# A change to a kernel

A Trainium2 kernel in Tile for eight cores. Each change is traced through the code before it is run; then its result is given, and at the end why.

## The inputs

From the reference program:

~~~python
D_MODEL = 1024
BATCH = 1
SEQ = 1024
DEPTH = 1
CHUNK = 64
N_META = 16
META_PAD = CHUNK - N_META
A_HEADS = 6
A_DK = 64
A_DV = 64
A_WIDTH = A_HEADS * A_DV
B_HEADS = 6
B_HEADDIM = 64
B_WIDTH = B_HEADS * B_HEADDIM
B_GROUPS = 2
B_DSTATE = 128
B_CONV = 4
B_CONV_DIM = B_WIDTH + 2 * B_GROUPS * B_DSTATE
C_GROUPS = 16
C_GROUP_CH = 16
C_WIDTH = C_GROUPS * C_GROUP_CH
C_STATE = 64
D_MIX = A_WIDTH + B_WIDTH + C_WIDTH
D_FF = 4 * D_MODEL
SPLITS = (A_WIDTH, A_WIDTH, A_WIDTH, A_WIDTH, B_WIDTH, B_CONV_DIM, B_HEADS, C_WIDTH)
D_IN = sum(SPLITS)
ALPHA = (2 * DEPTH) ** 0.25
BETA = (8 * DEPTH) ** -0.25
LN_EPS = 1e-5
RMS_EPS = 1e-6
S5_MAX_RE = -1e-4
kernel_name = 'hybrid_hgrn2_ssd_s5_deepnorm'
_first_inputs = setup_float32
_narrow_inputs = setup_float32
~~~

The reference program's inputs, by name, type and shape, before any split over the cores:

~~~text
x: bfloat16 [1, 1024, 1024]
meta_tokens: bfloat16 [16, 1024]
w_in: bfloat16 [1, 1024, 3078]
hgrn_lb_logits: bfloat16 [1, 384]
hgrn_norm_w: bfloat16 [1, 64]
m2_conv_w: bfloat16 [1, 4, 896]
m2_conv_b: bfloat16 [1, 896]
m2_dt_bias: bfloat16 [1, 6]
m2_a_log: bfloat16 [1, 6]
m2_d: bfloat16 [1, 6]
m2_norm_w: bfloat16 [1, 384]
s5_a_re: bfloat16 [1, 16, 64]
s5_a_im: bfloat16 [1, 16, 64]
s5_log_dt: bfloat16 [1, 16]
s5_b_re: bfloat16 [1, 16, 64, 16]
s5_b_im: bfloat16 [1, 16, 64, 16]
s5_c_re: bfloat16 [1, 16, 16, 64]
s5_c_im: bfloat16 [1, 16, 16, 64]
s5_d: bfloat16 [1, 256]
s5_glu_w: bfloat16 [1, 256, 256]
s5_glu_b: bfloat16 [1, 256]
w_out: bfloat16 [1, 1024, 1024]
ln1_g: bfloat16 [1, 1024]
ln1_b: bfloat16 [1, 1024]
w_mlp_in: bfloat16 [1, 1024, 4096]
w_mlp_out: bfloat16 [1, 4096, 1024]
ln2_g: bfloat16 [1, 1024]
ln2_b: bfloat16 [1, 1024]
~~~

## The kernel

This version passes the check below. Parts that the changes do not touch are left out, as marked.

~~~python
import math
import numpy as np
import ml_dtypes
import concourse.bass as bass
from concourse import mybir
AF = mybir.ActivationFunctionType
OP = mybir.AluOpType
AX = mybir.AxisListType
BF = mybir.dt.bfloat16
F32 = mybir.dt.float32
ALPHA = 2.0 ** 0.25
SH = ("core_a", "core_b", "hbm")
SYNC = lambda: mybir.DependencyInfo(mybir.DependencyClass.Sync, mybir.DependencyReason.DATA)
def input_shard_spec():
    return {
        "s5_a_re": (None, SH, None),
        "s5_a_im": (None, SH, None),
        "s5_log_dt": (None, SH),
        "s5_b_re": (None, SH, None, None),
        "s5_b_im": (None, SH, None, None),
        "s5_c_re": (None, SH, None, None),
        "s5_c_im": (None, SH, None, None),
        "s5_d": (None, SH),
    }
def _const_bf():
    a = np.zeros((128, 8, 128), np.float32)
    i = np.arange(128)
    s, t = i[:, None], i[None, :]
    for l in range(5):
        h = 1 << l
        a[:, l] = (s // (2 * h) == t // (2 * h)) & (s % (2 * h) < h) & (t % (2 * h) >= h)
    a[:, 5] = s == t
    a[:, 6] = s <= t
    a[:, 7] = s > t
    return a.reshape(128, 1024).astype(ml_dtypes.bfloat16)
def _rank_table():
    t = np.zeros((8, 17), np.float32)
    for r in range(8):
        t[r, 0] = r == 0
        t[r, 1:9] = np.arange(8) < r
        t[r, 9:17] = 1.0 - t[r, 1:9]
    return t
def _iota_row():
    row = np.concatenate([np.arange(9), 8.0 * np.arange(130)])
    p, c = np.arange(128)[:, None], np.arange(32)[None, :]
    return np.concatenate([np.tile(row, (128, 1)), p // 64 == c // 16], axis=1).astype(np.float32)
def kernel(tc, ins, outs):
    nc = tc.nc
    V, A, T, G, SP = nc.vector, nc.scalar, nc.tensor, nc.gpsimd, nc.sync
    GRP = [list(range(8))]
    id_d = nc.inline_tensor(np.eye(128).astype(ml_dtypes.bfloat16), name="id_d")
    cbf_d = nc.inline_tensor(_const_bf(), name="cbf_d")
    rk_d = nc.inline_tensor(_rank_table(), name="rk_d")
    io_d = nc.inline_tensor(_iota_row(), name="io_d")
    with tc.sbuf_pool(name="sb", bufs=1) as sb, tc.sbuf_pool(name="wr", bufs=9) as wr, \
            tc.psum_pool(name="ps", bufs=1) as pp:
        TAG = dict(agr="tA9", hid="tA9", dg="tB8", lnr="tB8", sw="tC9", lh="tC9", xp="t2a", u4="u4", hn="t2a", mt="t2b", h1T="t2b",
                   xo="t2c", fo="t2c", um="t2d", yT="t2d", s5m5="s5m1", s5m6="s5m2", s5m7="s5m3", s5m8="s5m4",
                   osq="tst", yb="gs", yy="hT", n2="hT", y2="xb", osq2="fP", gl="s5args", gl2="trig", zse="lt", ydz="c32", sc6="tA",
                   z1="s5m1", z2="s5m2", zy="s5m3", oa="sq_")
        def st(shape, dt, name):
            return sb.tile(shape, dt, name=name, tag=TAG.get(name, name))
        def pt(shape, dt, tag, bufs):
            return pp.tile(shape, dt, name="ps_" + tag, tag=tag, bufs=bufs)
        def small(shape, dt, name, src, eng=None):
            t = st(shape, dt, name)
            (eng or SP).dma_start(out=t[:], in_=src)
            return t
        win = ins["w_in"][0].rearrange("(k p) c -> p k c", p=128)
        last = []
        def wload(src, cols, nk, split, depth=2):
            t = wr.tile([128, nk, cols], BF, name="w", tag="w")
            step = nk // split
            for i in range(split):
                d = SP.dma_start(out=t[:, i * step:(i + 1) * step, :], in_=src[:, i * step:(i + 1) * step, :])
                if len(last) >= depth:
                    tc.add_manual_dep(d.ins, last[-depth].ins.name, SYNC(), reason="throttle")
                last.append(d)
                if spacing[0]:
                    next_small()
            return t
        wo_v = ins["w_out"][0].rearrange("(k p) c -> p k c", p=128)
        w1_v = ins["w_mlp_in"][0].rearrange("(k p) c -> p k c", p=128)
        w2_v = ins["w_mlp_out"][0].rearrange("(k p) c -> p k c", p=128)
        w_o, w1, w2 = [], [], []
        jobs = [(w_o, wo_v[:, 4 * i:4 * i + 4, :], 1024, 4) for i in range(2)]
        jobs += [(w1, w1_v[:, :, 512 * i:512 * i + 512], 512, 8) for i in range(8)]
        jobs += [(w2, w2_v[:, 4 * i:4 * i + 4, :], 1024, 4) for i in range(8)]
        gate_op = []
        def prefetch(n):
            for _ in range(n):
                if jobs:
                    if len(jobs) <= 16 and not gate_op:
                        held[0] += 1
                        continue
                    dst, src, cols, nk = jobs.pop(0)
                    n0 = len(last)
                    dst.append(wload(src, cols, nk, 4, 3))
                    if gate_op and len(gate_op) == 1:
                        for d in last[n0:n0 + 3]:
                            tc.add_manual_dep(d.ins, gate_op[0].name, SYNC(), reason="exchange first")
                        gate_op.append(None)
                    while held[0] and gate_op:
                        held[0] -= 1
                        prefetch(1)
        held = [0]
        def sp(dst, src):
            SP.dma_start(out=dst, in_=src)
        A.preload_act_table_set("natural_log_exp_and_others")
        pid = A.partition_id()
        xo = st([128, 1024], BF, "xo")
        xp = st([16, 1024], BF, "xp")
        rk = st([128, 17], F32, "rk")
        x2 = ins["x"][0]
        A.dma_start(out=xp[:], in_=x2[bass.ds(((pid * 128) + 1008) % 1024, 16), :])
        A.dma_start(out=xo[:], in_=x2[bass.ds(pid * 128, 128), :])
        A.dma_start(out=rk[:], in_=rk_d[bass.ds(pid, 1), :].partition_broadcast(128))
        ldt_b = st([128, 1], BF, "ldt_b")
        for g in range(2):
            G.dma_start(out=ldt_b[g * 64:(g + 1) * 64, :], in_=ins["s5_log_dt"][0:1, g:g + 1].partition_broadcast(64))
        are_b = small([128, 1], BF, "are_b", ins["s5_a_re"][0].rearrange("g (n o) -> (g n) o", o=1), G)
        aim_b = small([128, 1], BF, "aim_b", ins["s5_a_im"][0].rearrange("g (n o) -> (g n) o", o=1), G)
        iot = small([128, 171], F32, "iot", io_d[:, :], G)
        ident = st([128, 128], BF, "ident")[:]
        mt = st([16, 1024], BF, "mt")
        cw = st([35, 128], BF, "cw")
        b6 = st([128, 2, 6], BF, "b6")
        b16 = st([128, 2, 16], BF, "b16")
        c16 = st([32, 2, 64], BF, "c16")
        s5d = st([32, 1], BF, "s5d")
        d3 = st([128, 3], BF, "d3")
        cbf = st([128, 1024], BF, "cbf")
        nwa = st([128, 64], BF, "nwa")
        nwb = st([128, 384], BF, "nwb")
        gluw = st([32, 8, 256], BF, "gluw")
        glub = st([128, 256], BF, "glub")
        ln8 = st([16, 128], BF, "ln8")
        d3s = ins["m2_d"][0:1, :].rearrange("o (m e) -> o m e", e=2)
        smalls = [
            (mt[:], ins["meta_tokens"][:, :]),
            (cw[0:28, :], ins["m2_conv_w"][0].rearrange("j (m p) -> (j m) p", p=128)),
            (cw[28:35, :], ins["m2_conv_b"][0].rearrange("(m p) -> m p", p=128)),
            (b6[:, 0, :], ins["m2_dt_bias"][0:1, :].partition_broadcast(128)),
            (b6[:, 1, :], ins["m2_a_log"][0:1, :].partition_broadcast(128)),
            (cbf[:], cbf_d[:, :]),
            (b16[:, 0, :], ins["s5_b_re"][0].rearrange("g n c -> (g n) c")),
            (b16[:, 1, :], ins["s5_b_im"][0].rearrange("g n c -> (g n) c")),
            (c16[:, 0, :], ins["s5_c_re"][0].rearrange("g c n -> (g c) n")),
            (c16[:, 1, :], ins["s5_c_im"][0].rearrange("g c n -> (g c) n")),
            (s5d[:], ins["s5_d"][0].rearrange("(c o) -> c o", o=1)),
            (d3[0:64, :], d3s[:, :, 0].partition_broadcast(64)),
            (d3[64:128, :], d3s[:, :, 1].partition_broadcast(64)),
            (nwa[:], ins["hgrn_norm_w"][0:1, :].partition_broadcast(128)),
            (nwb[:], ins["m2_norm_w"][0:1, :].partition_broadcast(128)),
            (gluw[:], ins["s5_glu_w"][0].rearrange("(r c) o -> c r o", c=32)),
            (glub[:], ins["s5_glu_b"][0:1, :].partition_broadcast(128)),
            (ln8[0:8, :], ins["ln1_g"][0].rearrange("(k p) -> k p", p=128)),
            (ln8[8:16, :], ins["ln1_b"][0].rearrange("(k p) -> k p", p=128)),
        ]
        def next_small():
            if smalls:
                sp(*smalls.pop(0))
        spacing = [False]
        w_f = wload(win[:, :, 384:768], 384, 8, 2)
        sp(ident, id_d[:, :])
        next_small()
        next_small()
        spacing[0] = True
        w_q = wload(win[:, :, 0:384], 384, 8, 2)
        w_u = wload(win[:, :, 2816:3078], 262, 8, 2)
        w_x0 = wload(win[:, :, 1920:2368], 448, 8, 2)
        w_x1 = wload(win[:, :, 2368:2816], 448, 8, 2)
        w_i = wload(win[:, :, 768:1152], 384, 8, 2)
        w_g = wload(win[:, :, 1152:1536], 384, 8, 2)
        w_z = wload(win[:, :, 1536:1920], 384, 8, 2)
        prefetch(1)
        eps = st([128, 2], F32, "eps")
        c32 = st([128, 3, 128], F32, "c32")
        tri32, up32, one32 = c32[:, 0, :], c32[:, 1, :], c32[:, 2, :]
        trib = cbf[:, 768:896]
        flag = rk[:, 0:1]
        nflag = st([128, 1], F32, "nflag")
        um = st([32, 8, 144], BF, "um")
        ur = st([32, 8, 144], BF, "ur")
        yg = st([128, 8, 32], BF, "yg")
        yr = st([128, 8, 32], BF, "yr")
        agm = st([128, 594], BF, "agm")
        agr = st([128, 8, 594], BF, "agr")
        fr = [st([128, 8, 512], BF, f"fr{i}")[:] for i in range(2)]
        h64 = lambda ap: ap.rearrange("p (h c) -> p h c", c=64)
        b64 = lambda ap, p=128: ap.unsqueeze(2).to_broadcast([p, 6, 64])
        q3 = lambda t: t[:].rearrange("p (a b) -> p a b", a=3)
        with tc.collective(replica_groups=GRP, sems=5,
                           shared_outs=[ur[:], yr[:], agr[:], fr[0], fr[1]]) as cc:
            ET = mybir.EngineType
            order = tc.manual_schedule(engines={ET.PE, ET.DVE, ET.Activation, ET.Pool})
            order.__enter__()
            def weave(a, b):
                n, m, j = len(a), len(b), 0
                for i in range(n):
                    a[i]()
                    while j < m and j * n <= (i + 1) * m - n:
                        b[j]()
                        j += 1
                for i in range(j, m):
                    b[i]()
            Sx = st([128, 432], F32, "Sx")
            shi = st([128, 6, 128], BF, "shi")
            kt = st([128, 2, 8, 32], BF, "kt")
            zero = st([128, 384], BF, "zero")
            xb = st([128, 7, 147], BF, "xb")
            xd = st([128, 2, 6], F32, "xd")
            V.memset(eps[:, 0:1], 1e-6)
            V.memset(eps[:, 1:2], 1e-5)
            V.memset(c32[:, 2, :], 1.0)
            V.memset(xd[:], 0.0)
            V.memset(Sx[:], 1.0)
            V.memset(xb[:, :, 0:3], 0.0)
            V.memset(zero[:], 0.0)
            V.memset(shi[:], 0.0)
            V.memset(kt[:], 0.0)
            sc = st([128, 24], F32, "s5sc")
            A.activation(sc[:, 2:3], ldt_b[:], AF.Exp)
            hT = st([128, 8, 144], BF, "hT")
            pxo = [pt([128, 4, 128], BF, "a", 2) for _ in range(2)]
            for k in range(8):
                T.transpose(pxo[k // 4][:, k % 4, :], xo[:, k * 128:(k + 1) * 128], ident)
            pxp = pt([128, 2, 8, 16], BF, "b", 2)
            for k in range(8):
                T.transpose(pxp[:, 0, k, :], xp[:, k * 128:(k + 1) * 128], ident[0:16, 0:16])
                T.transpose(pxp[:, 1, k, :], mt[:, k * 128:(k + 1) * 128], ident[0:16, 0:16])
            A.copy(hT[:, 0:4, 16:144], pxo[0][:])
            V.tensor_copy(hT[:, 4:8, 16:144], pxo[1][:])
            V.tensor_scalar(nflag[:], flag, -1.0, 1.0, OP.mult, OP.add)
            tmpm = st([128, 8, 16], F32, "tmpm")
            V.tensor_scalar(tmpm[:], pxp[:, 1], flag, None, OP.mult)
            V.scalar_tensor_tensor(hT[:, :, 0:16], pxp[:, 0], nflag[:], tmpm[:], OP.mult, OP.add)
            pcw = pt([128, 35], BF, "b", 2)
            T.transpose(pcw[:], cw[:], ident[0:35, 0:35])
            cwT = st([128, 35], F32, "cwT")
            V.tensor_copy(cwT[:], pcw[:])
            A.preload_act_table_set("sigmoid_and_others")
            dg = st([128, 28, 128], BF, "dg")
            dorder = [j * 7 + m for m in range(7) for j in range(4)]
            dgop = lambda e, i: (lambda: e.tensor_scalar(dg[:, i, :], ident, cwT[:, i:i + 1], None, OP.mult))
            for i in dorder[16:28]:
                dgop(G, i)()
            MAGIC = 12582912.0
            C1 = 6.28125
            C2 = float(np.float32(2 * math.pi - 6.28125))
            C3 = 2 * math.pi - 6.28125 - C2
            PI = 3.1415925
            kk = st([128, 140], F32, "s5kk")
            trig = st([128, 2, 139], F32, "trig")
            mag = st([128, 9], F32, "mag")
            ea = st([128, 6], F32, "ea")
            args = st([128, 2, 139], F32, "s5args")
            def reduce_(x, k):
                return [lambda: V.tensor_scalar(k, x, 1.0 / (2 * math.pi), MAGIC, OP.mult, OP.add),
                        lambda: V.tensor_scalar(k, k, -MAGIC, None, OP.add),
                        lambda: V.scalar_tensor_tensor(x, k, -C1, x, OP.mult, OP.add),
                        lambda: V.scalar_tensor_tensor(x, k, -C2, x, OP.mult, OP.add),
                        lambda: V.scalar_tensor_tensor(x, k, -C3, x, OP.mult, OP.add)]
            s5a = [lambda: V.tensor_copy(sc[:, 0:1], are_b[:]),
                   lambda: V.tensor_copy(sc[:, 1:2], aim_b[:]),
                   lambda: V.tensor_scalar(sc[:, 0:1], sc[:, 0:1], -1e-4, None, OP.min),
                   lambda: V.tensor_tensor(sc[:, 4:5], sc[:, 1:2], sc[:, 2:3], OP.mult),
                   lambda: V.tensor_tensor(sc[:, 3:4], sc[:, 0:1], sc[:, 2:3], OP.mult)]
            s5a += reduce_(sc[:, 4:5], kk[:, 0:1])
            s5a += [lambda: V.tensor_scalar(args[:, 0, :], iot[:, 0:139], sc[:, 4:5], None, OP.mult)]
            s5a2 = reduce_(args[:, 0, :], kk[:, 0:139])
            s5a2 += [lambda: V.tensor_scalar(args[:, 0, :], args[:, 0, :], PI, -PI, OP.min, OP.max),
                     lambda: V.scalar_tensor_tensor(args[:, 1, :], args[:, 0, :], -1.0, args[:, 0, :], OP.mult, OP.min),
                     lambda: V.tensor_scalar(args[:, 1, :], args[:, 1, :], math.pi / 2, None, OP.add)]
            weave([dgop(V, i) for i in dorder[0:16]], s5a)
            def projT(w, c0, n):
                p = pt([128, n, 144], F32, "a", 2)
                for m in range(n):
                    for k in range(8):
                        T.matmul(p[:, m, :], w[:, k, c0 + m * 128:c0 + (m + 1) * 128], hT[:, k, :],
                                 start=(k == 0), stop=(k == 7))
                return p
            fP = st([128, 432], F32, "fP")
            kb = st([128, 432], BF, "kb")
            qv = st([128, 432], BF, "qv")
            sq_ = st([128, 432], F32, "sq_")
            flat = lambda p: p[:].rearrange("p a b -> p (a b)")
            pf = projT(w_f, 0, 3)
            A.activation(fP[:], flat(pf), AF.Sigmoid)
            A.activation(kb[:], flat(pf), AF.Sigmoid, scale=-1.0)
            pq = projT(w_q, 0, 3)
            A.activation(sq_[:], flat(pq), AF.Sigmoid)
            prefetch(2)
            A.preload_act_table_set("natural_log_exp_and_others")
            b632 = st([128, 2, 6], F32, "b632")
            V.tensor_copy(b632[:], b6[:])
            pdt = pt([128, 2, 6], F32, "b", 2)
            for k in range(8):
                T.matmul(pdt[:, 0, :], hT[:, k, 16:144], w_u[:, k, 0:6], start=(k == 0), stop=(k == 7))
            for k in range(8):
                T.matmul(pdt[0:16, 1, :], hT[:, k, 0:16], w_u[:, k, 0:6], start=(k == 0), stop=(k == 7))
            pu = pt([128, 2, 144], F32, "c", 2)
            for m in range(2):
                for k in range(8):
                    T.matmul(pu[:, m, :], w_u[:, k, 6 + m * 128:134 + m * 128], hT[:, k, :], start=(k == 0), stop=(k == 7))
            prefetch(1)
            G.tensor_copy(c32[:, 0:2, :], cbf[:, 768:1024].rearrange("p (a b) -> p a b", a=2))
            X = [st([128, 432], BF, f"X{l}") for l in range(7)]
            def view(t, l):
                h = 1 << l
                if l <= 3:
                    v = t[:].rearrange("p (n two h) -> p n two h", two=2, h=h)
                    return (lambda e: v[:, :, e, :]), (lambda e: v[:, :, e, h - 1:h].to_broadcast([128, 432 // (2 * h), h]))
                v = t[:].rearrange("p (a b) -> p a b", a=3)[:, :, 16:144].rearrange("p a (n two h) -> p a n two h", two=2, h=h)
                n = 128 // (2 * h)
                if n == 1:
                    return (lambda e: v[:, :, 0, e, :]), (lambda e: v[:, :, 0, e, h - 1:h].to_broadcast([128, 3, h]))
                return (lambda e: v[:, :, :, e, :]), (lambda e: v[:, :, :, e, h - 1:h].to_broadcast([128, 3, n, h]))
            def level(l):
                Pv, Pb = view(fP, l)
                Sv, _ = view(Sx, l)
                Xv, _ = view(X[l], l)
                qq, _ = view(qv, l)
                kk_, _ = view(kb, l)
                return [lambda: V.tensor_tensor(Xv(0), kk_(0), Sv(0), OP.mult),
                        lambda: V.tensor_tensor(Sv(0), Sv(0), Pb(1), OP.mult),
                        lambda: V.tensor_tensor(Xv(1), qq(1), Pv(1), OP.mult),
                        lambda: V.tensor_tensor(Pv(1), Pv(1), Pb(0), OP.mult)]
            xa = st([128, 2, 6], F32, "xa")
            xe = st([128, 2, 6], F32, "xe")
            dtt = st([128, 2, 6], F32, "dtt")
            dA = st([128, 2, 6], F32, "dA")
            tA = st([128, 6, 128], F32, "tA")
            lv0 = level(0)
            for op in lv0[:2]:
                op()
            V.tensor_tensor(xd[:, 0, :], pdt[:, 0, :], b632[:, 0, :], OP.add)
            V.tensor_tensor(xd[0:16, 1, :], pdt[0:16, 1, :], b632[0:16, 0, :], OP.add)
            V.scalar_tensor_tensor(xa[:], xd[:], -1.0, xd[:], OP.mult, OP.min)
            A.activation(xe[:], xa[:], AF.Exp)
            A.activation(xe[:], xe[:], AF.Ln, bias=1.0)
            A.activation(ea[:], b632[:, 1, :], AF.Exp)
            A.activation(mag[:], iot[:, 0:9], AF.Exp, scale=sc[:, 3:4])
            for m in range(2):
                for s4 in range(4):
                    A.copy(um[:, 4 * m + s4, :], pu[32 * s4:32 * s4 + 32, m, :])
            i0 = cc.remote_dma_broadcast_einops(ur[:], um[:], remote_sem=cc.sems[0], rearrange="R p S f -> S p R f")
            cc.wait_inc(cc.sems[0], i0, acquire=[ur[:]])
            V.tensor_tensor(qv[:], flat(pq), sq_[:], OP.mult)
            weave(lv0[2:] + level(1), s5a2)
            for op in level(2):
                op()
            V.scalar_tensor_tensor(dtt[:], xd[:], 0.0, xe[:], OP.max, OP.add)
            V.scalar_tensor_tensor(dA[:], dtt[:], -1.0, ea[:].unsqueeze(1).to_broadcast([128, 2, 6]), OP.mult, OP.mult)
            xc = st([128, 7, 144], BF, "xc")
            wcol = [(w_x0, 0), (w_x0, 128), (w_x0, 256), None, (w_x1, 64), (w_x1, 192), (w_x1, 320)]
            lt = st([128, 6, 128], BF, "lt")
            GR = ((0, 1, 2), (3, 4, 5), (6,))
            def xproj(grp):
                p = pt([128, 3, 144], F32, "a", 2)
                for i, m in enumerate(grp):
                    if m == 3:
                        for half, (w, c0) in enumerate(((w_x0, 384), (w_x1, 0))):
                            for k in range(8):
# ... lines 365 to 370 left out
                A.copy(xb[:, grp[0]:grp[0] + len(grp), 3:147], p[:, 0:len(grp), :])
            def conv(grp):
                pcv = pt([128, 3, 144], F32, "b", 2)
                for i, m in enumerate(grp):
                    for j in range(4):
                        T.matmul(pcv[:, i, :], dg[:, j * 7 + m, :], xb[:, m, j:j + 144], start=(j == 0), stop=(j == 3))
                for i, m in enumerate(grp):
                    A.activation(xc[:, m, :], pcv[:, i, :], AF.Silu, bias=cwT[:, 28 + m:29 + m])
            for h in range(6):
                G.tensor_scalar(tA[:, h, :], tri32, dA[:, 0, h:h + 1], None, OP.mult)
            xproj(GR[0])
            xproj(GR[1])
# ... lines 383 to 397 left out
            V.tensor_tensor(ecp[:], ecp[:], dtt[0:16, 1, :], OP.mult)
            V.tensor_scalar(ecp[:], ecp[:], flag[0:16, :], None, OP.mult)
            DD = st([128, 9], F32, "DD")
            V.tensor_copy(DD[:, 3:9], ecs[:, 2, :])
# ... lines 402 to 417 left out
            for m in range(3):
                G.tensor_scalar(dgd[:, m, :], ident, d33[:, m:m + 1], None, OP.mult)
            d32 = st([32, 1], F32, "d32")
            G.tensor_copy(d32[:], s5d[:])
            drep = st([32, 4, 32], BF, "drep")
            G.tensor_scalar(drep[:], ident[0:32, 0:32].unsqueeze(1).to_broadcast([32, 4, 32]), d32[:], None, OP.mult)
            crw = craw[:].rearrange("p i g n -> p i (g n)")
            c32t = st([128, 2, 32], F32, "c32t")
            nr, den, t0, t1, sre, sim = (sc[:, i:i + 1] for i in (5, 6, 7, 10, 8, 9))
            lre, lim, bim_ = sc[:, 0:1], sc[:, 1:2], pw[:, 1, 1:2]
            s5b = [lambda: V.tensor_tensor(t0, lre, lre, OP.mult),
# ... lines 429 to 431 left out
                   lambda: V.tensor_tensor(pw[:, 1], mag[:], trig[:, 0, 0:9], OP.mult),
                   lambda: V.tensor_scalar(nr, pw[:, 0, 1:2], -1.0, None, OP.add),
                   lambda: V.tensor_scalar(npw[:], pw[:], -1.0, None, OP.mult),
                   lambda: V.tensor_tensor(t0, nr, lre, OP.mult),
                   lambda: V.tensor_tensor(t1, nr, lim, OP.mult),
# ... lines 437 to 439 left out
                   lambda: V.tensor_tensor(sim, sim, den, OP.mult),
                   lambda: V.tensor_scalar(tb[:, 0], brm[:, 1], sim, None, OP.mult),
                   lambda: V.tensor_scalar(tb[:, 1], brm[:, 0], sim, None, OP.mult),
                   lambda: V.scalar_tensor_tensor(bb[:, 0], brm[:, 0], sre, tb[:, 0], OP.mult, OP.subtract),
                   lambda: V.scalar_tensor_tensor(bb[:, 1], brm[:, 1], sre, tb[:, 1], OP.mult, OP.add)]
# ... lines 445 to 511 left out
            for a in range(3):
                V.scalar_tensor_tensor(agm[:, a * 64:a * 64 + 64], spre[:, a * 64:a * 64 + 64], DD[:, a:a + 1], psa[0][:, a, :], OP.mult, OP.add)
            i2 = cc.remote_dma_broadcast_einops(agr[:], agm[:], remote_sem=cc.sems[2], repeat="R p f -> S p R f")
            cc.wait_inc(cc.sems[2], i2, acquire=[agr[:]])
            gs = st([128, 384], F32, "gs")
            gw = st([128, 384], F32, "gw")
            zs = st([128, 384], F32, "zs")
            def gate(w, t):
                p = pt([128, 384], F32, "a", 2)
                for k in range(8):
                    T.matmul(p[:], hT[:, k, 16:144], w[:, k, :], start=(k == 0), stop=(k == 7))
                A.activation(t[:], p[:], AF.Silu)
# ... lines 524 to 533 left out
            for b in range(4):
                src = ur[:].rearrange("p r (j t) -> p t r j", t=8)
                for hf in range(2):
                    A.copy(u4[32 * b:32 * b + 32, hf], src[:, 7 - 4 * hf - b])
            def bc(ap, n):
                return ap.unsqueeze(1).to_broadcast([128, n, 32])
            def bp(ap, n):
                return ap.unsqueeze(2).to_broadcast([128, n, 32])
            cp = st([128, 2, 9, 32], BF, "cp")
            bpw = st([128, 2, 8, 32], BF, "bpw")
# ... lines 544 to 578 left out
            for a in range(3):
                for e in range(2):
                    r = slice(e * 64, e * 64 + 64)
                    x5, x6 = q3(X[5])[r, a, 16:144], q3(X[6])[r, a, 16:144]
                    T.matmul(phi[e][0:32, a, 32:64], x5[:, 0:32], x5[:, 32:64], start=True, stop=True)
# ... lines 584 to 601 left out
            def gram(h):
                a, e = h // 2, h % 2
                r = slice(e * 64, e * 64 + 64)
                sm = sb.tile([128, 6, 128], BF, name="sm", tag="sm", bufs=3)
                pgs = []
                for j0 in (0, 3):
                    pg = pt([128, 3, 128], F32, "c" if h % 2 else "a", 2)
                    for j in range(3):
                        l = j0 + j
                        lh = q3(X[l])[r, a, 16:144] if l < 5 else q3(kb)[r, a, 16:144]
                        rh = q3(X[l])[r, a, 16:144] if l < 5 else q3(qv)[r, a, 16:144]
                        T.matmul(pg[:, j, :], lh, rh, start=True, stop=True)
                    pgs.append(pg)
                return sm, pgs
            def mask(sm, pgs, h, extra):
                m3 = lambda j0: cbf[:, j0 * 128:j0 * 128 + 384].rearrange("p (a b) -> p a b", a=3)
                g1 = sb.tile([128, 3, 128], BF, name="g1", tag="g1", bufs=2)
                A.copy(g1[:], pgs[1][:])
                ops = []
                if h % 2:
                    g0 = sb.tile([128, 3, 128], BF, name="g0", tag="g1", bufs=2)
                    A.copy(g0[:], pgs[0][:])
                    ops.append(lambda: V.tensor_tensor(sm[:, 3:6, :], g1[:], m3(3), OP.mult))
                    ops.append(lambda: V.tensor_tensor(sm[:, 0:3, :], g0[:], m3(0), OP.mult))
                else:
                    ops.append(lambda: V.tensor_tensor(sm[:, 0:3, :], pgs[0][:], m3(0), OP.mult))
                    ops.append(lambda: V.tensor_tensor(sm[:, 3:6, :], g1[:], m3(3), OP.mult))
                weave(ops, list(extra))
            def av(h, sm):
                a, e = h // 2, h % 2
                v_ = vm[:, h * 64:h * 64 + 64]
                for l in range(6):
                    T.matmul(po[e][:, a, :], sm[:, l, :], v_, start=False, stop=False)
            sms = {}
            def gm(h, extra=()):
                sm, pgs = gram(h)
                mask(sm, pgs, h, extra)
                sms[h] = sm
            gm(0)
# ... lines 641 to 691 left out
            for b in range(4):
                r = slice(32 * b, 32 * b + 32)
                A.copy(kt[r, 1, 3 - b:8, :], pk[r, 0:5 + b, :])
                A.copy(kt[r, 0, 7 - b:8, :], pk[r, 0:1 + b, :])
            gm(3, wops)
            av(2, sms[2])
            sw = st([128, 7, 576], BF, "sw")
            for R in (5, 0, 1, 6, 2, 3, 4):
                (G if R in (5, 6) else V).tensor_tensor(
                    sw[:, R, :].rearrange("p (h c) -> p h c", c=64),
                    agr[:, R, 0:576].rearrange("p (h c) -> p h c", c=64),
                    wq[:, R, :].unsqueeze(2).to_broadcast([128, 9, 64]), OP.mult)
            gm(4)
            av(3, sms[3])
            gm(5)
            av(4, sms[4])
            ydz = st([128, 384], F32, "ydz")
            V.tensor_tensor(ydz[:], pyd[:], zs[:], OP.mult)
            ygv = yg[:].rearrange("p s (h j) -> p h s j", h=2)
            py = pt([128, 2, 128], F32, "b", 2)
            for ho in range(2):
                terms = [(kt[:, 1, 4 * ho:4 * ho + 4, :], u4o[1])]
                if ho:
                    terms.append((kt[:, 0, 4:8, :], u4o[0]))
                terms += [(cp[:, i, 1 + 4 * ho:5 + 4 * ho, :], xst[:, i]) for i in range(2)]
                for n_, (lh, rh) in enumerate(terms):
                    T.matmul(py[:, ho, :], lh.rearrange("p t c -> p (t c)"), rh, start=(n_ == 0), stop=(n_ == len(terms) - 1))
            A.activation(ygv, py[:].rearrange("p h (s j) -> p h s j", s=8), AF.Gelu_apprx_tanh)
            i1 = cc.remote_dma_broadcast_einops(yr[:], yg[:], remote_sem=cc.sems[1], rearrange="R p S f -> S p R f")
            cc.wait_inc(cc.sems[1], i1, acquire=[yr[:]])
            av(5, sms[5])
            pyo = [pt([128, 192], F32, t, 2) for t in ("b", "c")]
            RS = [7, 0, 1, 5, 2, 3, 4, 6]
            def comb(R):
                for h in range(6):
                    a, r = h // 2, slice((h % 2) * 64, (h % 2) * 64 + 64)
                    rhs = sw[r, R, a * 64:a * 64 + 64] if R < 7 else spre[r, a * 64:a * 64 + 64]
                    T.matmul(po[h % 2][:, a, :], qt[r, a, 16:144], rhs, start=False, stop=(R == 6 and a == 2))
                for g in range(2):
                    rhs = sw[:, R, 192 + 192 * g:384 + 192 * g] if R < 7 else spre[:, 192 + 192 * g:384 + 192 * g]
                    T.matmul(pyo[g][:], xc[:, 5 + g, 16:144], rhs, start=(R == 7), stop=(R == 6))
            for R in RS[:4]:
                comb(R)
            yy = st([128, 1024], BF, "yy")
            y2 = st([32, 8, 128], BF, "y2")
            y2v = y2[:].rearrange("p r (j h b) -> p b r h j", h=2, b=4)
            for b in range(4):
                src = yr[32 * b:32 * b + 32].rearrange("p r (h j) -> p r h j", h=2)
                for hf in range(2):
                    (A.copy if hf else V.tensor_copy)(y2v[:, b, :, hf], src[:, :, hf])
            pgl = pt([128, 256], F32, "a", 2)
            for R in range(8):
                T.matmul(pgl[:], y2[:, R, :], gluw[:, R, :], start=(R == 0), stop=(R == 7))
            pyn = pt([128, 256], BF, "a", 2)
            for R in range(8):
                T.transpose(pyn[:, 32 * R:32 * R + 32], y2[:, R, :], ident[0:32, 0:32])
            gl = st([128, 256], F32, "gl")
            gl2 = st([128, 256], F32, "gl2")
            for R in RS[4:]:
                comb(R)
            V.tensor_tensor(gl[:], pgl[:], glub[:], OP.add)
            A.activation(gl2[:], gl[:], AF.Tanh, scale=0.5)
            A.preload_act_table_set("sqrt_and_others")
            V.tensor_scalar(gl2[:], gl2[:], 0.5, 0.5, OP.mult, OP.add)
            V.tensor_tensor(yy[:, 768:1024], gl2[:], pyn[:], OP.mult)
            oa = st([128, 384], F32, "oa")
            yb = st([128, 384], F32, "yb")
            osq = st([128, 384], F32, "osq")
            osq2 = st([128, 384], F32, "osq2")
            ss = st([128, 8], F32, "ss")
            ev = lambda t, e: t[:].rearrange("p (a e c) -> p a e c", e=2, c=64)[:, :, e, :]
            for e in range(2):
                A.activation(ev(osq, e), po[e][:], AF.Square)
            for g in range(2):
                V.tensor_tensor(yb[:, 192 * g:192 * g + 192], pyo[g][:], zse[:, 192 * g:192 * g + 192], OP.mult)
            V.tensor_tensor(yb[:], yb[:], ydz[:], OP.add)
            V.tensor_reduce(ss[:, 0:6], h64(osq[:]), AX.X, OP.add)
            A.activation(osq2[:], yb[:], AF.Square)
            A.activation(ss[:, 0:6], ss[:, 0:6], AF.Sqrt, bias=eps[:, 0:1], scale=1.0 / 64)
            for e in range(2):
                V.tensor_tensor(ev(oa, e), po[e][:], ev(gw, e), OP.mult)
            V.tensor_reduce(ss[:, 6:8], osq2[:].rearrange("p (g c) -> p g c", g=2), AX.X, OP.add)
            A.activation(ss[:, 6:8], ss[:, 6:8], AF.Sqrt, bias=eps[:, 0:1], scale=1.0 / 192)
            V.reciprocal(ss[:, 0:6], ss[:, 0:6])
            V.tensor_tensor(h64(yy[:, 0:384]), h64(oa[:]), b64(ss[:, 0:6]), OP.mult)
            V.reciprocal(ss[:, 6:8], ss[:, 6:8])
            for g in range(2):
                V.scalar_tensor_tensor(yy[:, 384 + 192 * g:576 + 192 * g], yb[:, 192 * g:192 * g + 192], ss[:, 6 + g:7 + g],
                                       nwb[:, 192 * g:192 * g + 192], OP.mult, OP.mult)
            lnr = st([128, 4, 1024], BF, "lnr")
            for i, nm in enumerate(("ln1_g", "ln1_b", "ln2_g", "ln2_b")):
                SP.dma_start(out=lnr[:, i, :], in_=ins[nm][0:1, :].partition_broadcast(128))
            AH = 1.1875
            ida = st([128, 2, 128], BF, "ida")
            G.tensor_scalar(ida[:, 0, :], ident, AH, None, OP.mult)
            G.tensor_scalar(ida[:, 1, :], ident, ALPHA - AH, None, OP.mult)
            pl8 = pt([128, 16], BF, "c", 2)
            T.transpose(pl8[:], ln8[:], ident[0:16, 0:16])
            lnT = st([128, 16], F32, "lnT")
            A.copy(lnT[:], pl8[:])
            pm = [pt([128, 512], F32, t, 1) for t in ("d", "e")]
            for i in range(2):
                for j in range(2):
                    T.matmul(pm[i][:], ida[:, j, :], xo[:, i * 512:i * 512 + 512], start=(j == 0), stop=False)
            yT = st([128, 8, 128], BF, "yT")
            for k0, n, eng, tg in ((0, 3, A.copy, "a"), (6, 2, A.copy, "a"), (3, 3, V.tensor_copy, "b")):
                pyT = pt([128, 3, 128], BF, tg, 2)
                for k in range(n):
                    T.transpose(pyT[:, k, :], yy[:, (k0 + k) * 128:(k0 + k + 1) * 128], ident)
                eng(yT[:, k0:k0 + n, :], pyT[:, 0:n, :])
            KO = (0, 1, 2, 6, 7, 3, 4, 5)
            for i in range(2):
                for k in KO:
                    T.matmul(pm[i][:], yT[:, k, :], w_o[k // 4][:, k % 4, i * 512:i * 512 + 512], start=False, stop=(k == 5))
            prefetch(2)
            stt = st([128, 2, 6], F32, "l1s")
            mv = st([128, 4], F32, "l1m")
            for i in range(2):
                V.bn_stats(stt[:, i, :], pm[i][:])
            V.bn_aggr(mv[:, 0:2], stt[:].rearrange("p a b -> p (a b)"))
            A.activation(mv[:, 2:3], mv[:, 1:2], AF.Sqrt, bias=eps[:, 1:2])
            V.reciprocal(mv[:, 2:3], mv[:, 2:3])
            V.scalar_tensor_tensor(mv[:, 3:4], mv[:, 0:1], -1.0, mv[:, 2:3], OP.mult, OP.mult)
            hn = st([128, 1024], BF, "hn")
            A.activation(hn[:, 0:512], pm[0][:], AF.Identity, bias=mv[:, 3:4], scale=mv[:, 2:3])
            V.tensor_scalar(hn[:, 512:1024], pm[1][:], mv[:, 0:1], mv[:, 2:3], OP.subtract, OP.mult)
            h1T = st([128, 8, 128], BF, "h1T")
            phT = [pt([128, 5, 128], BF, "a", 2) for _ in range(2)]
            for k in (0, 4, 1, 5, 2, 6, 3, 7):
                T.transpose(phT[k >= 4][:, k % 4, :], hn[:, k * 128:(k + 1) * 128], ident)
            for k in range(4):
                A.activation(h1T[:, k, :], phT[0][:, k, :], AF.Identity, bias=lnT[:, 8 + k:9 + k], scale=lnT[:, k:k + 1])
                V.tensor_scalar(h1T[:, k + 4, :], phT[1][:, k, :], lnT[:, k + 4:k + 5], lnT[:, 12 + k:13 + k], OP.mult, OP.add)
            lh = st([128, 2, 1024], F32, "lh")
            h1 = lh[:, 0, :]
            G.tensor_tensor(h1, hn[:], lnr[:, 0, :], OP.mult)
            G.tensor_tensor(h1, h1, lnr[:, 1, :], OP.add)
            hid = st([128, 32, 128], BF, "hid")
            KM = (0, 4, 1, 5, 2, 6, 3, 7)
            for i in range(8):
                p = pt([128, 4, 128], F32, "c" if i % 2 else "b", 2)
                for j in range(4):
                    for n_, k in enumerate(KM):
                        T.matmul(p[:, j, :], w1[i][:, k, j * 128:j * 128 + 128], h1T[:, k, :], start=(n_ == 0), stop=(n_ == 7))
                rl = sb.tile([128, 4, 128], BF, name="rl", tag="rl", bufs=2)
                prefetch(1)
                A.activation(rl[:], p[:], AF.Relu)
                V.tensor_tensor(hid[:, 4 * i:4 * i + 4, :], rl[:], rl[:], OP.mult)
            pf2 = [pt([128, 512], F32, t, 1) for t in ("d", "e")]
            def mlp2(k, i):
                T.matmul(pf2[i][:], hid[:, k, :], w2[k // 4][:, k % 4, i * 512:i * 512 + 512], start=(k == 0), stop=(k == 31))
            for k in range(28):
                for i in range(2):
                    mlp2(k, i)
            for i in range(2):
                for k in range(28, 32):
                    mlp2(k, i)
            r2 = lh[:, 1, :]
            fo = st([128, 1024], BF, "fo")
            st2 = st([128, 2, 6], F32, "l2s")
            mv2 = st([128, 4], F32, "l2m")
            for i in range(2):
                s = slice(i * 512, i * 512 + 512)
                V.scalar_tensor_tensor(r2[:, s], h1[:, s], ALPHA, pf2[i][:], OP.mult, OP.add)
                V.bn_stats(st2[:, i, :], r2[:, s])
            V.bn_aggr(mv2[:, 0:2], st2[:].rearrange("p a b -> p (a b)"))
            A.activation(mv2[:, 2:3], mv2[:, 1:2], AF.Sqrt, bias=eps[:, 1:2])
            V.reciprocal(mv2[:, 2:3], mv2[:, 2:3])
            V.scalar_tensor_tensor(mv2[:, 3:4], mv2[:, 0:1], -1.0, mv2[:, 2:3], OP.mult, OP.mult)
            n2 = st([128, 1024], BF, "n2")
            for i in range(2):
                for hh in range(2):
                    s = slice(i * 512 + hh * 256, i * 512 + hh * 256 + 256)
                    A.activation(n2[:, s], r2[:, s], AF.Identity, bias=mv2[:, 3:4], scale=mv2[:, 2:3])
                    V.tensor_tensor(n2[:, s], n2[:, s], lnr[:, 2, s], OP.mult)
                    V.tensor_tensor(fo[:, s], n2[:, s], lnr[:, 3, s], OP.add)
                s = slice(i * 512, i * 512 + 512)
                inc = cc.remote_dma_broadcast_einops(fr[i], fo[:, s], remote_sem=cc.sems[3 + i], repeat="R p f -> S p R f")
                cc.wait_inc(cc.sems[3 + i], inc, acquire=[fr[i]])
            ov = outs[0][0].rearrange("(r p) d -> p r d", p=128)
            for i in range(2):
                s = slice(i * 512, i * 512 + 512)
                SP.dma_start(out=ov[:, :, s], in_=fr[i])
            order.__exit__(None, None, None)
~~~

## The check

Each version is built for the chip and then run in the instruction-level simulator with its race detector on. The run must end, and the outputs must be finite and agree with the reference within bounds. A version can fail by a data race, a semaphore race, a deadlock, NaN or inf, wrong values, a read of memory that it has not written, or a refusal by the build. The simulator fills memory that was never written with NaN and refuses most reads of bytes that still belong to an earlier tile. Tile gives a tile its slot at its first write; tiles of one tag take their slots in the order in which the code first writes them, while other ready work may be reordered; a deadlock over slots is found when the kernel is built.

## Change 1, to the kernel above

~~~diff
--- before.py
+++ after.py
@@ -2,6 +2,12 @@
 import numpy as np
 import ml_dtypes
 import concourse.bass as bass
+from concourse.libnrt import (
+    TRN2_NUM_CORES_PER_NODE,
+    PhysicalAddress,
+    get_dma_mask_from_physical,
+    logical_to_physical_core_id,
+)
 from concourse import mybir
 AF = mybir.ActivationFunctionType
 OP = mybir.AluOpType
@@ -22,6 +28,10 @@
         "s5_c_im": (None, SH, None, None),
         "s5_d": (None, SH),
     }
+def _to_root(core):
+    src, dst = (logical_to_physical_core_id(c, node_id_4=0, trn_type="TRN2") for c in (core, core - core % 8))
+    pa = PhysicalAddress.from_phys(dst)
+    return pa.rid, pa.pnc, get_dma_mask_from_physical(src, dst)
 def _const_bf():
     a = np.zeros((128, 8, 128), np.float32)
     i = np.arange(128)
@@ -186,7 +196,7 @@
         yr = st([128, 8, 32], BF, "yr")
         agm = st([128, 594], BF, "agm")
         agr = st([128, 8, 594], BF, "agr")
-        fr = [st([128, 8, 512], BF, f"fr{i}")[:] for i in range(2)]
+        fr = [st([128, 7, 512], BF, f"fr{i}")[:] for i in range(2)]
         h64 = lambda ap: ap.rearrange("p (h c) -> p h c", c=64)
         b64 = lambda ap, p=128: ap.unsqueeze(2).to_broadcast([p, 6, 64])
         q3 = lambda t: t[:].rearrange("p (a b) -> p a b", a=3)
@@ -866,10 +876,20 @@
                     V.tensor_tensor(n2[:, s], n2[:, s], lnr[:, 2, s], OP.mult)
                     V.tensor_tensor(fo[:, s], n2[:, s], lnr[:, 3, s], OP.add)
                 s = slice(i * 512, i * 512 + 512)
-                inc = cc.remote_dma_broadcast_einops(fr[i], fo[:, s], remote_sem=cc.sems[3 + i], repeat="R p f -> S p R f")
-                cc.wait_inc(cc.sems[3 + i], inc, acquire=[fr[i]])
+            order.__exit__(None, None, None)
+            got = [sum(_to_root(core)[2].bit_count() for core in range(1, 8))] * 2
+            for arm in tc.SwitchCoreId([ET.Pool], n=TRN2_NUM_CORES_PER_NODE):
+                rank = arm.logical % 8
+                if rank:
+                    rid, pnc, mask = _to_root(arm.logical)
+                    for i in range(2):
+                        cc.remote_dma(fr[i][:, rank - 1, :], fo[:, i * 512:i * 512 + 512], remote_sem=cc.sems[3 + i],
+                                      pid=pnc, routing_id=rid, dma_engine_mask=mask)
+                else:
+                    for i in range(2):
+                        cc.wait_inc(cc.sems[3 + i], got[i], acquire=[fr[i]])
             ov = outs[0][0].rearrange("(r p) d -> p r d", p=128)
+            SP.dma_start(out=ov[:, 0, :], in_=fo[:])
             for i in range(2):
                 s = slice(i * 512, i * 512 + 512)
-                SP.dma_start(out=ov[:, :, s], in_=fr[i])
-            order.__exit__(None, None, None)
+                SP.dma_start(out=ov[:, 1:8, s], in_=fr[i])
~~~

### Trace

1. Hunks in order:
   - The import brings in `TRN2_NUM_CORES_PER_NODE` and three address helpers.
   - `_to_root(core)` returns a routing id, a physical core and a DMA engine mask for a route from `core` to `core - core % 8`.
   - `fr` goes from `[128, 8, 512]` to `[128, 7, 512]` BF, two tiles with tags `fr0` and `fr1`, still listed in `shared_outs`.
   - Two broadcasts of `fo` halves on `cc.sems[3]` and `cc.sems[4]`, with their waits, go out. `order.__exit__` moves up.
   - A `SwitchCoreId` on Pool comes in: ranks 1..7 send, rank 0 waits.
   - The output becomes `ov[:, 0, :]` from `fo` and `ov[:, 1:8, s]` from `fr[i]`, on SP.

2. Space. Each `fr` tile falls from 8*512*2 = 8192 to 7*512*2 = 7168 bytes per partition. The pair frees 2048 bytes and no tag is added, so space cannot be the cause of a refusal.

3. Send shapes. For rank 1, i=0, the destination `fr[0][:, 0, :]` is [128, 512] BF and the source `fo[:, 0:512]` is [128, 512] BF. Rank 4, i=1 pairs `fr[1][:, 3, :]` with `fo[:, 512:1024]`. Rank 7 uses index 6, the last of 7. Source and destination are both SBUF and of equal dtype. The seven destination rows are disjoint, so no two senders write the same bytes at the root. Bounds hold at 0, 3 and 6.

4. Output shapes at the root. `ov` is (p, 8, 1024) after the rearrange. `ov[:, 0, :]` is [128, 1024], as is `fo`. `ov[:, 1:8, s]` is [128, 7, 512], as is `fr[i]`. Rank r sits at index r-1 and lands in output block r. Root's own block comes from its `fo`. The three stores touch disjoint DRAM and cover all 8 blocks. On rank 0 the placement is right.

5. Is `fo` complete when Pool sends it? The last writer of each quarter is `V.tensor_tensor(fo[:, s], n2[:, s], lnr[:, 3, s], OP.add)`, four trips of 256 columns. The sends and the SP store read `fo` as a tile, so Tile records read-after-write from VectorE to Pool and SP. `fo` shares tag `t2c` with `xo`, whose last printed use is the `ida` matmul, long before. The `wait_inc` calls removed with the broadcasts acquired only `fr`, none of them `fo`. Leaving the manual order earlier removes only program order, not data edges.

6. Semaphores at rank 0. `got` is the sum of mask bit counts for cores 1..7, used for both i. Each half has its own semaphore, 3 or 4, so increments of half 0 cannot fill the wait on half 1. Within one semaphore the wait asks for the full total of all seven sends. The Trainium skill's DMA page warns that when DMAs in flight share a semaphore, one DMA's early completions can fill a partial count meant for another, so such a count does not name which bytes landed; the full sum is no such partial count. The premise is that one send contributes exactly its mask's bit count; the code for `remote_dma` is not printed, so that point stays conditional. The sum is over logical cores of chip 0, whereas `_to_root(arm.logical)` is per core; for a run on cores 0..7 these are the same seven masks.

7. Could a send start before rank 0's `fr` is free? `fr0` and `fr1` are used by no printed tile but themselves, and both are in `shared_outs`, the list that the collective holds for remote writers. No earlier reader of those bytes exists, so there is no write-after-read to lose.

8. Does any core wait for something never sent? Only `else` holds `wait_inc`, so ranks 1..7 do not wait on `sems[3]` or `sems[4]`. Rank 0 receives seven sends per half. No cycle among the waits appears in the printed lines.

9. Who writes `fr` on ranks 1..7? Formerly each core's `fr[i]` was filled by the eight broadcasts and acquired by its own `wait_inc`. Now the only destination core is `core - core % 8`. On rank 3, for instance, `cc.remote_dma(fr[i][:, 2, :], ...)` names rank 0's bytes at that address, not rank 3's own. A search of the printed lines finds no memset, copy or other DMA into `fr`.

10. Who reads `fr` on ranks 1..7? `SP.dma_start(out=ov[:, 1:8, s], in_=fr[i])` stands outside the `for arm` loop and outside any rank test, so all eight cores run it. On rank 3 it moves 128 x 7 x 512 elements that nothing ever wrote, twice. Could a line close this? The `if rank:` ends before `ov`, and the two halves differ only in `s` and in which `fr[i]` they read; none does. The bytes hold the NaN fill and go to that core's output.

11. The store from `fo` on those ranks also misplaces data: rank 3 writes its own 128 rows into block 0, where rank 0's rows belong. Even with `fr` written, seven cores' outputs would differ from the reference. The design thus assumes that rank 0's output alone counts; whether the check reads only that one is not shown in the code.

12. Weighing. Rank 0's data path closes at steps 3 to 6. The unconditional SP store on seven cores reads never-written `fr` on every schedule, before any comparison of outputs. NaN in those outputs and misplaced block 0 would follow from it. The forecast is a failure by reading unwritten memory. The main doubt is that the check may look at rank 0 alone and tolerate copies of fill elsewhere, in which case the version would pass.

Verdict before the run: it reads memory that it has not written, or goes out of bounds (chance of passing: 42 in 100).

### Result

The version read memory that it had not written, or went out of bounds.

~~~text
concourse.bass_interp.WorkerFailure: Worker process crashed during simulation: 2 (exit code 1), 3 (exit code 1), 4 (exit code 1), 5 (exit code 1), 6 (exit code 1), 7 (exit code 1), 8 (exit code 1)
Worker 2 raised RuntimeError: Attempt to read data for sbuf tensor fr0_193 (id: 45) accessed memory that's uninitialized
(The other workers' errors are in this exception's `raised`, and on stderr.)
~~~

## Trying a fix

Steps 9 and 10 found it: `fr0` in the message is the tile of `fr[0]`. Workers 2 to 8 are likely ranks 1 to 7, where nothing fills it, yet change 1's store to `ov[:, 1:8, s]` runs on every rank. A repair can confine that store, and step 11's misplaced one, to rank 0.

~~~diff
--- before.py
+++ after.py
@@ -879,4 +879,5 @@
             order.__exit__(None, None, None)
             got = [sum(_to_root(core)[2].bit_count() for core in range(1, 8))] * 2
+            ov = outs[0][0].rearrange("(r p) d -> p r d", p=128)
             for arm in tc.SwitchCoreId([ET.Pool], n=TRN2_NUM_CORES_PER_NODE):
                 rank = arm.logical % 8
@@ -889,7 +890,6 @@
                     for i in range(2):
                         cc.wait_inc(cc.sems[3 + i], got[i], acquire=[fr[i]])
-            ov = outs[0][0].rearrange("(r p) d -> p r d", p=128)
-            SP.dma_start(out=ov[:, 0, :], in_=fo[:])
-            for i in range(2):
-                s = slice(i * 512, i * 512 + 512)
-                SP.dma_start(out=ov[:, 1:8, s], in_=fr[i])
+                    G.dma_start(out=ov[:, 0, :], in_=fo[:])
+                    for i in range(2):
+                        s = slice(i * 512, i * 512 + 512)
+                        G.dma_start(out=ov[:, 1:8, s], in_=fr[i])
~~~

Only the rank 0 arm now reads `fr`, and each such read waits for that arm's announced count, so the unwritten read is gone. The stores go out from Pool, the one engine of the switch. No tile is added. The risks are a check that compares every core's output, which ranks 1 to 7 no longer write, and a send that adds another count than its mask's bits, which the crash could have hidden. Both seem less likely than a pass. Chance of passing: 73 in 100.

The patched version passed the check.

The run confirms that `fr` and `fo` stores confined to rank 0's arm pass, and that the check accepts no store from ranks 1 to 7; it was not run on a chip. The patch cures the fault and keeps the send to one root. It gives up the stores' own SP queue. No run tested the `fo` move alone. `_to_root` still fixes `node_id_4=0`; the printed code does not show what that gives on another node.

## Why change 1 failed

The message shows the rule at work, which holds for most reads, this store's among them: a read needs bytes that some write has filled on that same core. An announced wait does not supply them: at the join the other arms are padded up to the largest count, so there the wait is met with no data arriving. Before the change, all eight cores' broadcasts filled every core's `fr`. On a chip (not run) such a read would probably send leftover bytes to seven cores' outputs, while rank 0's store is unaffected.

The trace in hindsight. The forecast was right, and steps 9 and 10 decided it. Step 8 is false in "ranks 1..7 do not wait": their stores from `fr` after the join wait for the largest announced count, which the join's padding meets; its finding of no cycle still holds. Step 12's "NaN in those outputs and misplaced block 0 would follow" is false, and so is the end of step 10, that the bytes "go to that core's output": the simulator refused the read itself, so no output was compared. Step 12's doubt, that with rank 0 alone looked at "the version would pass", is false too: the patched version passes with no store on the senders, yet the failing one crashed at the read. The second fault of step 11, seven cores storing their rows in block 0, is absent from the patched version. Step 6 rested on the unprinted `remote_dma`; the patched version keeps the same sum over seven masks, which supports it in the simulator.

To carry over. When an all-core broadcast becomes a send to one root, check each remaining read of the receive buffer, and see that no core reads bytes that nothing filled there: drop such a read, guard it, for instance in the root's arm, or fill the bytes first; a wait padded at the join does not show that data arrived.
